# A change to a kernel

A Trainium2 kernel in Tile. Each change is traced through the code before it is run; then its result is given, and at the end why.

## The inputs

From the reference program:

~~~python
D_MODEL = 1024
BATCH = 1
SEQ = 1024
DEPTH = 1
D_MIX = D_MODEL
D_MLSTM = D_MIX // 2
N_MLSTM_HEADS = 4
MLSTM_HEAD_DIM = D_MLSTM // N_MLSTM_HEADS
D_NA = D_MIX - D_MLSTM
N_NA_HEADS = 8
NA_HEAD_DIM = D_NA // N_NA_HEADS
GRID_W = 64
WIN_H_MAX = 8
WIN_W = 16
CHUNK = 128
CONV_W = 3
N_GATE = 4 * N_MLSTM_HEADS
D_FF = 4 * D_MODEL
D_PLE = 256
RMS_EPS = 1e-6
SPLITS = (D_MLSTM, D_MLSTM, D_MLSTM, D_MLSTM, N_GATE, D_NA, D_NA, D_NA)
D_IN_PROJ = sum(SPLITS)
kernel_name = "hybrid_mlstm_natten_block"
_first_inputs = setup_inputs
_narrow_inputs = setup_inputs
~~~

The reference program's inputs, by name, type and shape:

~~~text
x: float32 [1, 1024, 1024]
p: float32 [1, 1, 1024, 256]
norm1_g: float32 [1, 1024]
w_in: float32 [1, 1024, 3600]
conv_w: float32 [1, 3, 1024]
conv_b: float32 [1, 1024]
gate_b: float32 [1, 16]
mlstm_norm_g: float32 [1, 4, 128]
q_norm_g: float32 [1, 8, 64]
k_norm_g: float32 [1, 8, 64]
rpb: float32 [1, 8, 15, 31]
w_out: float32 [1, 1024, 1024]
norm2_g: float32 [1, 1024]
w_ff1: float32 [1, 1024, 4096]
w_ff2: float32 [1, 4096, 1024]
ple_norm_g: float32 [1, 1024]
w_ple_gate: float32 [1, 1024, 1024]
w_ple_up: float32 [1, 256, 1024]
~~~

## The kernel

This version passes the check below. Parts that the changes do not touch are left out, as marked.

~~~python
import numpy as np
import concourse.bacc as _bacc
import concourse.bass as bass
import concourse.tile as tile
from concourse import mybir
from concourse._compat import with_exitstack
from concourse.bass_utils import run_bass_kernel_spmd
F32 = mybir.dt.float32
F32R = mybir.dt.float32r
AF = mybir.ActivationFunctionType
ALU = mybir.AluOpType
PSUM = bass.MemoryType.PSUM
DRAM = bass.MemoryType.DRAM
P = 128
T = 1024
D = 1024
KT = 8
NFILL = 1
NB0 = 3
LAG = 3
FINI = 2
TBJ = (0, 2, 4, 6)
MKEEP = 0
ORD = ('m0', 'n0', 'm1', 'n1', 'm2', 'm3', 'n2', 'n3')
GMC = (0, 2, 3, 4, 5)
FF = 4096
NEG = -1.0e30
EPS = 1e-6
KC0 = (0, 8, 24, 40)
KW = (24, 32, 32, 24)
V_G1, V_G2, V_G3, V_CW, V_CB, V_QG, V_KG = 0, 8, 16, 24, 48, 56, 60
NVEC = 64
C_ID, C_TF, C_TB, C_MF, C_MB, C_BLK, C_CM = 0, 128, 256, 384, 512, 640, 768
NCON = 768 + sum(KW)
@with_exitstack
def tile_block(ctx, tc, xT, pT, w_in, w_out, w_ff1, w_ff2, w_gate, w_up, vecs, gate_b, ng, rpbp, con,
# ... lines 37 to 39 left out
    V, S, G, TE = nc.vector, nc.scalar, nc.gpsimd, nc.tensor
    def dump(name, ap):
        if name in dbg:
            nc.sync.dma_start(dbg[name], ap)
    cp = ctx.enter_context(tc.tile_pool(name="cp", bufs=1))
    big = ctx.enter_context(tc.tile_pool(name="big", bufs=1))
    wp_ctx = tc.tile_pool(name="wp", bufs=2)
    wp = wp_ctx.__enter__()
    dr = ctx.enter_context(tc.tile_pool(name="dr", bufs=1, space=DRAM))
    pmm = ctx.enter_context(tc.tile_pool(name="pmm", bufs=3, space=PSUM))
    def utile(name):
        return big.tile([P, T], F32R, tag="u", bufs=16, name=name)
    def utile32(name):
        return big.tile([P, T], F32, tag="u", bufs=16, name=name)
    def htile(name):
        return big.tile([P, T], F32, tag="h", bufs=8, name=name)
    def mmps(name):
        return pmm.tile([P, 512], F32, tag="mm", name=name)
    vec = cp.tile([P, NVEC], F32, name="vec")
    x_raw = {}
    def vcol(off, j):
        return vec[:, off + j : off + j + 1]
    cn = cp.tile([P, NCON], F32, name="cn")
    ident = cn[:, C_ID : C_ID + P]
    blk = cn[:, C_BLK : C_BLK + P]
    ones = cp.tile([P, P], F32, name="ones")
    V.memset(ones, 1.0)
    epsc = cp.tile([P, 1], F32, name="epsc")
    V.memset(epsc, EPS)
    mhalf = cp.tile([P, 64], F32, name="mhalf")
    V.memset(mhalf, -0.5)
    qgs = cp.tile([P, 4], F32, name="qgs")
    Rb = cp.tile([P, T], F32, name="Rb")
    vd = dr.tile([T, 512], F32, name="vd")
    ogd = dr.tile([T, 512], F32, name="ogd")
    nvd = dr.tile([T, 512], F32, name="nvd")
    qnd = [dr.tile([P, T], F32, name=f"qnd{t}") for t in range(8)]
    upd = [dr.tile([P, T], F32, name=f"upd{e}") for e in range(8)]
    mqd = [dr.tile([P, T], F32, name=f"mqd{t}") for t in range(8)]
    zd = [dr.tile([P, FF // 256, T], F32, name=f"zd{i}") for i in range(3)]
    zd.append(dr.tile([P, FF // 256, 512], F32, name="zd3"))
    Md = dr.tile([P, P], F32, name="Md")
    rnd = [dr.tile([16, P], F32, name=f"rnd{t}") for t in range(8)]
    tabI = [dr.tile([P, 15 * KW[cb]], F32, name=f"tabI{cb}") for cb in range(4)]
    tabU = [dr.tile([P, 15 * KW[cb]], F32, name=f"tabU{cb}") for cb in range(4)]
    last_lo, t_last = [None], [None, None]
    def split(pool, raw, n, tag, name, bufs=None, act_hi=True, lo_eng=None):
        hi = pool.tile([P, n], F32R, tag=tag + "h", name=name + "h", bufs=bufs)
        lo = pool.tile([P, n], F32R, tag=tag + "l", name=name + "l", bufs=bufs)
        if act_hi:
            S.activation(hi, raw, AF.Copy)
        else:
            V.tensor_copy(hi, raw)
        last_lo[0] = (lo_eng or V).tensor_tensor(lo, raw, hi.bitcast(F32), op=ALU.subtract).ins
        return hi, lo
    def load_w(src, kt, n, name, pool=None, tag="w", act_hi=True):
        pool = pool or wp
        raw = pool.tile([P, kt * n], F32, tag=tag + "r", name=name + "r", bufs=3)
        nc.sync.dma_start(raw.rearrange("p (k n) -> p k n", n=n), src)
        hi, lo = split(pool, raw, kt * n, tag, name, act_hi=act_hi)
        v = lambda t: t.rearrange("p (k n) -> p k n", n=n)
        return v(hi), v(lo)
    def wview(w, k0, k1, c0, c1):
        return w[k0 * P : k1 * P, c0:c1].rearrange("(k p) n -> p k n", p=P)
    def passes(ahi, alo, bhi, blo):
        return ((ahi, bhi), (ahi, blo), (alo, bhi))
    def sumsq_to_rstd(acc, cols, name):
        n = len(cols)
        ps = mmps(name + "ps")
        for i in range(n):
            TE.matmul(ps[:, i : i + 1], acc[:, i * P : (i + 1) * P], ones[:, 0:1], start=True, stop=True)
        ms = cp.tile([P, KT], F32, tag="ms", name=name + "ms", bufs=2)
        V.tensor_scalar(ms[:, :n], ps[:, :n], 1.0 / D, EPS, op0=ALU.mult, op1=ALU.add)
        rs = cp.tile([P, KT], F32, tag="rs", name=name + "rs", bufs=2)
        G.tensor_tensor(rs[:, :n], ms[:, :n], mhalf[:, :n], op=ALU.pow)
        return rs
    def bcast_rstd(rs, cols, name, ps_=None):
        for i0 in range(0, len(cols), 4):
            pr = (ps_ or mmps)(f"{name}R{i0}")
            for i in range(i0, i0 + 4):
                TE.matmul(pr[:, (i - i0) * P : (i - i0 + 1) * P], rs[:, i : i + 1].broadcast_to([P, P]), ident,
                          start=True, stop=True)
            S.activation(Rb[:, cols[i0] * P : (cols[i0] + 4) * P], pr, AF.Copy)
    def sw_blocks(j, h1, h2, g1, g2, ta, tb, alloc, B, own):
        def block(nm, src, g):
            hi, lo = alloc(nm, j)
            if g is None:
                t_last[1] = S.activation(hi, src, AF.Copy).ins
                t_last[0] = V.tensor_tensor(lo, src, hi.bitcast(F32), op=ALU.subtract).ins
            else:
                S.activation(hi, src, AF.Copy, scale=g)
                V.scalar_tensor_tensor(lo, src, g, hi.bitcast(F32), op0=ALU.mult, op1=ALU.subtract)
            B[nm, j] = hi, lo
# ... lines 133 to 137 left out
        S.activation(t3, b12, AF.Copy, scale=g1)
        V.scalar_tensor_tensor(t3, b22, g2, t3, op0=ALU.mult, op1=ALU.subtract)
        V.scalar_tensor_tensor(t2, b11, g1, t3, op0=ALU.mult, op1=ALU.add)
# ... lines 141 to 143 left out
        G.tensor_tensor(d1, b12, b11, op=ALU.subtract)
        block("t3", t3, None)
        block("t1", d1, g1)
        V.scalar_tensor_tensor(t4, b21, g2, t2, op0=ALU.mult, op1=ALU.subtract)
        block("t4", t4, None)
    def sw_prep(nm, srcs, s1, E_):
        raw = []
        for f in range(2):
            r = wp.tile([P, T], F32, tag="wr", name=f"{nm}_{f}r", bufs=3)
            nc.sync.dma_start(r.rearrange("p (k n) -> p k n", n=P), srcs[f])
            raw.append(r)
        a11, a12, a21, a22 = raw[0][:, 0:512], raw[0][:, 512:], raw[1][:, 0:512], raw[1][:, 512:]
        w = {}
        def put(t_, n, names, x_):
            hi, lo = split(wp, t_, n, "w", f"{nm}_{x_}")
            v = lambda y_: y_.rearrange("p (s k n) -> p s k n", k=4, n=P)
            for i, y_ in enumerate(names):
                w[y_] = v(hi)[:, i], v(lo)[:, i]
        put(raw[0], T, ("11", "12"), "a")
        E_.tensor_tensor(s1, a21, a22, op=ALU.add)
        E_.tensor_tensor(a21, a11, a21, op=ALU.subtract)
        E_.tensor_tensor(a11, s1, a11, op=ALU.subtract)
        E_.tensor_tensor(a12, a12, a11, op=ALU.subtract)
        put(raw[0], T, ("s2", "s4"), "b")
        put(raw[1], T, ("s3", "22"), "c")
        w["ins"] = last_lo[0]
        put(s1, 512, ("s1",), "d")
        return w
    def sw_prods(nm, w, B, z, part, ps_):
        def prod(an, bn):
            ps = ps_(f"{nm}_{an}_{bn}")
            for j in range(4):
                for i, (x_, y_) in enumerate(passes(w[an][0][:, j], w[an][1][:, j], *B[bn, j])):
                    TE.matmul(ps, x_, y_, start=j == 0 and i == 0, stop=j == 3 and i == 2)
            return ps
        add = lambda o, a, b: V.tensor_tensor(o, a, b, op=ALU.add)
# ... lines 180 to 192 left out
    def ps_mix(pool, tag):
        def ps_(name):
            nps[0] += 1
            return mmps(name) if nps[0] % 8 in (5, 6, 7) else pool.tile([P, 512], F32, tag=tag, name=name)
        return ps_
    uhi, ulo = [], []
    gates = cp.tile([P, KT, 16], F32, name="gates")
    gk = {n: cp.tile([P, 64], F32, name=n) for n in ("aa", "MP", "wpv", "wj", "enm")}
    pj_ctx = tc.tile_pool(name="pj", bufs=2)
    pj = pj_ctx.__enter__()
    ngb = pj.tile([P, 512], F32, name="ngb", bufs=1)
    gbb = pj.tile([P, 16], F32, name="gbb", bufs=1)
    m0p_ctx = tc.tile_pool(name="m0p", bufs=5, space=PSUM)
    m0p = m0p_ctx.__enter__()
    def tok_proj(c0, nm, evac, steps=None):
        ws = [load_w(wview(w_in, k, k + 4, c0, c0 + 256), 4, 256, f"{nm}_{k}") for k in (0, 4)]
        return (steps or tok_steps)(ws, nm, evac)
    def tok_steps(ws, nm, evac):
        for j in range(KT):
            js = slice(j * P, (j + 1) * P)
            ps = mmps(f"{nm}p{j}")
            for k in range(KT):
                wh, wl = ws[k // 4]
                for i, (a, b) in enumerate(passes(uhi[k][:, js], ulo[k][:, js], wh[:, k % 4], wl[:, k % 4])):
                    TE.matmul(ps[:, :256], a, b, start=k == 0 and i == 0, stop=k == KT - 1 and i == 2)
            t_ = pj.tile([P, 256], F32, tag="B", name=f"{nm}t{j}", bufs=3)
            evac(t_, ps[:, :256], j)
            yield
    def tok_halves(ws, nm, evac):
        pss = [(mmps(f"{nm}p{j}") if j > 4 else m0p.tile([P, 512], F32, tag="m0", name=f"{nm}p{j}"))[:, :256] for j in range(KT)]
        for k in range(KT):
            wh, wl = ws[k // 4]
            for j in range(KT):
                js = slice(j * P, (j + 1) * P)
                ps = pss[j]
                for i, (a, b) in enumerate(passes(uhi[k][:, js], ulo[k][:, js], wh[:, k % 4], wl[:, k % 4])):
                    TE.matmul(ps, a, b, start=k == 0 and i == 0, stop=k == KT - 1 and i == 2)
                if k == KT - 1:
                    with tc.issue_after(t_last[1]):
                        evac(pj.tile([P, 256], F32, tag="B", name=f"{nm}t{j}", bufs=3), ps, j)
            yield
    def proj_o(q, steps=None):
        cs = slice(q * 256, (q + 1) * 256)
        def evac(t_, ps, j):
            S.activation(t_, ps, AF.Sigmoid, scale=rs1[:, j : j + 1])
            V.tensor_tensor(t_, t_, ngb[:, cs], op=ALU.mult)
            nc.sync.dma_start(ogd[j * P : (j + 1) * P, cs], t_)
        return tok_proj(1536 + q * 256, f"o{q}", evac, steps)
    def proj_nv(q):
        def evac(t_, ps, j):
            S.activation(t_, ps, AF.Copy, scale=rs1[:, j : j + 1])
            nc.sync.dma_start(nvd[j * P : (j + 1) * P, q * 256 : (q + 1) * 256], t_)
        return tok_proj(3088 + q * 256, f"nv{q}", evac)
    with tc.tile_pool(name="m0", bufs=2) as m0:
        acc = wp.tile([P, T], F32, tag="wl", name="acc")
        def tm_weights(g, interleave=None):
            n = 256 + 16 * (g == 0)
            hi = m0.tile([P, KT, n], F32R, tag="tmh", name=f"tm{g}h")
            lo = m0.tile([P, KT, n], F32R, tag="tml", name=f"tm{g}l")
            def put(ks, cs, raw):
                S.activation(hi[:, ks, cs], raw, AF.Copy)
                V.tensor_tensor(lo[:, ks, cs], raw, hi[:, ks, cs].bitcast(F32), op=ALU.subtract)
            for k in range(0, KT, 2):
                raw = wp.tile([P, 2, 256], F32, tag="wr", name=f"tm{g}r{k}", bufs=3)
                nc.sync.dma_start(raw, wview(w_in, k, k + 2, 1024 + 256 * g, 1280 + 256 * g))
                if interleave:
                    interleave(k)
                    interleave(k + 1)
                put(slice(k, k + 2), slice(0, 256), raw)
                if k == 0 and g == 0:
                    raw = wp.tile([P, KT, 16], F32, tag="wr", name="tmgr", bufs=3)
                    nc.sync.dma_start(raw, wview(w_in, 0, KT, 2048, 2064))
                    put(slice(0, KT), slice(256, 272), raw)
            return hi, lo
        def load_x(k):
            xr = wp.tile([P, T], F32, tag="wh", name=f"xr{k}")
            nc.scalar.dma_start(xr, xT[k * P : (k + 1) * P, :])
            h, l = utile(f"uh{k}"), utile(f"ul{k}")
            S.activation(h, xr, AF.Copy, scale=vcol(V_G1, k))
            V.scalar_tensor_tensor(l, xr, vcol(V_G1, k), h.bitcast(F32), op0=ALU.mult, op1=ALU.subtract)
            if k == 0:
                S.activation(acc, xr, AF.Square)
            else:
                sq = wp.tile([P, T], F32, tag="wl", name=f"sq{k}")
# ... lines 277 to 281 left out
        uph = m0.tile([P, 2, T], F32R, tag="tmh", name="uph")
        upl = m0.tile([P, 2, T], F32R, tag="tml", name="upl")
        for k in range(2):
            prw, urw = (wp.tile([P, T], F32, tag="wr", name=f"{nm}raw{k}", bufs=3) for nm in "pu")
            ph = m0.tile([P, T], F32R, tag="uph", name=f"p{k}h")
            pl = m0.tile([P, T], F32R, tag="upl", name=f"p{k}l")
# ... lines 288 to 297 left out
        for e in range(8):
            up = htile(f"up{e}")
            es = slice(e * P, (e + 1) * P)
            for hf in range(2):
                hs = slice(hf * 512, (hf + 1) * 512)
                ps = m0p.tile([P, 512], F32, tag="m0", name=f"up{e}_{hf}")
                for k in range(2):
                    (wh, wl), (ph, pl) = pu["u", k], pu["p", k]
                    for i, (a, b) in enumerate(passes(wh[:, es], wl[:, es], ph[:, hs], pl[:, hs])):
                        TE.matmul(ps, a, b, start=k == 0 and i == 0, stop=k == 1 and i == 2)
                S.activation(up[:, hs], ps, AF.Copy)
            ups.append(up)
        g0w = tm_weights(0, interleave=load_x)
        for e in range(8):
            nc.gpsimd.dma_start(upd[e], ups[e])
        nc.sync.dma_start(cn, con)
        nc.sync.dma_start(ngb, ng.broadcast_to([P, 512]))
        nc.sync.dma_start(gbb, gate_b.broadcast_to([P, 16]))
        tus = [htile(f"tus{i}") for i in range(2)]
        for t_ in tus:
            G.memset(t_[:, 0:1], 0.0)
        vo = [htile(f"vo{j}") for j in range(4)]
        vt = [vo[j // 2][:, (j % 2) * 512 : (j % 2 + 1) * 512] for j in range(KT)]
        def tm_mm(ps, n, k, w, j, first, last):
            js = slice(j * P, (j + 1) * P)
            for i, (a, b) in enumerate(passes(uhi[k][:, js], ulo[k][:, js], w[0][:, k], w[1][:, k])):
                TE.matmul(ps[:, :n], a, b, start=first and i == 0, stop=last and i == 2)
        def tm_evac(g, j, ps):
            r = rs1[:, j : j + 1]
            S.activation(vt[j][:, g * 256 : g * 256 + 256], ps[:, 0:256], AF.Copy, scale=r)
            if g == 0:
                V.scalar_tensor_tensor(gates[:, j, :], ps[:, 256:272], r, gbb, op0=ALU.mult, op1=ALU.add)
            else:
                nc.scalar.dma_start(vd[j * P : (j + 1) * P, :], vt[j])
        def tables(cb):
            kw = KW[cb]
            co = C_CM + sum(KW[:cb])
            tu = tus[cb // 2][:, (cb % 2) * 480 : (cb % 2) * 480 + 15 * kw].rearrange("p (a b) -> p a b", b=kw)
            c_off = KC0[cb] - 16 * cb + 8
            for h in range(8):
                src = bass.AP(rpbp.tensor, rpbp.offset + h * 15 * 47 + c_off, [[1, 16], [47, 15], [1, kw]])
                nc.scalar.dma_start(tu[h * 16 : (h + 1) * 16], src)
            V.tensor_tensor(tu, tu, cn[:, None, co : co + kw].broadcast_to([P, 15, kw]), op=ALU.add)
            nc.gpsimd.dma_start(tabU[cb], tu.rearrange("p a b -> p (a b)"))
            V.memset(tu[:, 0:3], NEG)
            V.memset(tu[:, 11:15], NEG)
            nc.gpsimd.dma_start(tabI[cb], tu.rearrange("p a b -> p (a b)"))
        pss = [m0p.tile([P, 512], F32, tag="m0", name=f"tmp0_{j}") for j in range(5)]
        pss += [mmps(f"tmp0_{j}") for j in (5, 6)]
        for k in range(KT):
            for j in range(7):
                tm_mm(pss[j], 272, k, g0w, j, k == 0, k == KT - 1)
        rs1 = sumsq_to_rstd(acc, range(KT), "n1")
        pss.append(mmps("tmp0_7"))
        for k in range(KT):
            tm_mm(pss[7], 272, k, g0w, 7, k == 0, k == KT - 1)
        g1w = tm_weights(1)
        for j in range(8):
            tm_evac(0, j, pss[j])
        bcast_rstd(rs1, range(KT), "n1", lambda n_: m0p.tile([P, 512], F32, tag="m0", name=n_))
        o0 = proj_o(0, tok_halves)
        for j in range(KT):
            ps = m0p.tile([P, 512], F32, tag="m0", name=f"tmp1_{j}")
            for k in range(KT):
                tm_mm(ps, 256, k, g1w, j, k == 0, k == KT - 1)
            tm_evac(1, j, ps)
            if j in TBJ:
                tables(TBJ.index(j))
        dump("rs1", rs1)
        dump("gates", gates)
    def run(it, n=None):
        for i, _ in enumerate(it):
            if n is not None and i == n - 1:
                return
    qk_m, na, B1 = {}, {}, {}
    with tc.tile_pool(name="pq", bufs=1) as pq:
        psq = ps_mix(m0p, "m0")
        def t_alloc(nm, j):
            t_ = pq.tile([P, 2, 512], F32R, tag="b", bufs=16, name=f"u{nm}_{j}")
            return t_[:, 0], t_[:, 1]
        def t_blocks(j):
            xs = []
            for s in range(2):
                k = j + 4 * s
                xs.append(htile(f"x{k}"))
                nc.sync.dma_start(xs[s], xT[k * P : (k + 1) * P, :])
                for h_ in range(2):
                    hs = slice(h_ * 512, (h_ + 1) * 512)
                    B1[f"{s + 1}{h_ + 1}", j] = uhi[k][:, hs], ulo[k][:, hs]
            sw_blocks(j, xs[0], xs[1], vcol(V_G1, j), vcol(V_G1, j + 4), htile(f"ta{j}"), htile(f"tb{j}"), t_alloc, B1, False)
        def qk_prep(c):
            pr, na_ = int(ORD[c][1]), ORD[c][0] == "n"
            cols = [(2064 if na_ else 0) + 512 * i + pr * P for i in range(2)]
            s1 = pq.tile([P, 512], F32, tag="s1", name=f"s1q_{c}") if c else s10
            return sw_prep(f"wq{c}", [wview(w_in, 0, 8, c0, c0 + P) for c0 in cols], s1, V if c == 0 else G)
        def finish_m(h, z, E_):
            for isk in range(2):
                t, r = 2 * h + isk, z[isk]
                E_.tensor_tensor(r, r, Rb, op=ALU.mult)
                ct = isk * 4 + h
                y = htile(f"mqk{t}")
                S.activation(y, r, AF.Identity, scale=vcol(V_CW, ct * 3 + 1), bias=vcol(V_CB, ct))
                V.scalar_tensor_tensor(y[:, 1:T], r[:, 0 : T - 1], vcol(V_CW, ct * 3), y[:, 1:T], op0=ALU.mult, op1=ALU.add)
                V.scalar_tensor_tensor(y[:, 0 : T - 1], r[:, 1:T], vcol(V_CW, ct * 3 + 2), y[:, 0 : T - 1], op0=ALU.mult, op1=ALU.add)
                S.activation(r, y, AF.Sigmoid)
                if isk:
                    S.activation(y, y, AF.Copy, scale=P ** -0.5)
                G.tensor_tensor(y, y, r, op=ALU.mult)
                if h >= MKEEP:
                    nc.scalar.dma_start(mqd[t], y)
                else:
                    qk_m[t] = y
        def finish_n(pr, z, E_):
            for isk in range(2):
                t, r = 2 * pr + isk, z[isk]
                E_.tensor_tensor(r, r, Rb, op=ALU.mult)
                nc.scalar.dma_start(qnd[t], r)
                sq = htile(f"nsq{t}")
                S.activation(sq, r, AF.Square)
                na[t] = sq
        def na_ssq(t):
            sq = na[t]
            pss = mmps(f"ns{t}")
            for c in range(8):
                TE.matmul(pss[:, c:16:8], sq[:, c * P : (c + 1) * P], blk[:, 0:P:64], start=True, stop=True)
            ms = cp.tile([P, 16], F32, tag="nms", name=f"nms{t}", bufs=2)
            V.tensor_scalar(ms, pss[:, 0:16], 1.0 / 64, EPS, op0=ALU.mult, op1=ALU.add)
            G.tensor_tensor(ms, ms, mhalf[:, 0:16], op=ALU.pow)
            na[t] = ms
        def na_store(t):
            pst = mmps(f"nt{t}")
            TE.transpose(pst[:16, 0:P], na[t], ident)
            rT = pj.tile([16, P], F32, tag="nrT", name=f"nrT{t}", bufs=1)
            V.tensor_copy(rT, pst[:16, 0:P])
            nc.sync.dma_start(rnd[t], rT)
        def gate_math():
            sc_ = htile("gsc")
            g5 = gates.rearrange("p c (d t h) -> p d t h c", d=2, t=2)
            lf = sc_[0:P, 0:64].rearrange("p (d h c) -> p d h c", d=2, h=4)
            ab = sc_[0:P, 64:128].rearrange("p (d h c) -> p d h c", d=2, h=4)
# ... lines 438 to 441 left out
            V.scalar_tensor_tensor(ab, lf, -1.0, lf, op0=ALU.mult, op1=ALU.max)
            S.activation(ab, ab, AF.Exp, scale=-1.0)
            V.tensor_scalar(wv_, ab, 1.0, None, op0=ALU.add)
            V.reciprocal(rc_.rearrange("p d h c -> p (d h c)"), wv_.rearrange("p d h c -> p (d h c)"))
# ... lines 446 to 484 left out
            MP = gk["MP"]
# ... lines 486 to 498 left out
            MW = sc_[0:P, 896:1024]
# ... lines 500 to 508 left out
            V.tensor_tensor(enm, bcum, Mt, op=ALU.add)
            S.activation(enm, enm, AF.Exp, scale=-1.0)
            V.tensor_tensor(MW[:, 64:128], MP, Mt, op=ALU.subtract)
            S.activation(MW[:, 64:128], MW[:, 64:128], AF.Exp)
            yield
            gps4 = mmps("gps4")
            TE.transpose(gps4[:, 0:P], MW, ident)
            MT_ = pj.tile([P, P], F32, name="MT_", bufs=1)
            V.tensor_copy(MT_, gps4[:, 0:P])
# ... lines 518 to 522 left out
        s10 = htile("s1q_0")[:, 0:512]
        for j in range(4):
            t_blocks(j)
        run(o0, 4)
        w = qk_prep(0)
        run(o0)
        gm = gate_math()
        zs = {}
        def finish_qk(c):
            (finish_m if ORD[c][0] == "m" else finish_n)(int(ORD[c][1]), zs.pop(c), G if c < 7 else V)
        todo = []
        for c in range(8):
            z = zs[c] = htile(f"zq{c}"), htile(f"zk{c}")
            sw_prods(f"q{c}", w, B1, z, 0, psq)
            if c:
                with tc.issue_after(w["ins"]):
                    finish_qk(c - 1)
            if c in GMC:
                next(gm, None)
            if c > 1 and ORD[c - 2][0] == "n":
                t = 2 * int(ORD[c - 2][1])
                na_ssq(t)
                todo.append(t)
            sw_prods(f"q{c}", w, B1, z, 1, psq)
            if c > 1 and ORD[c - 2][0] == "n":
                na_ssq(t + 1)
                todo.append(t + 1)
# ... lines 550 to 554 left out
        finish_qk(7)
# ... lines 556 to 558 left out
    m1p_ctx = tc.tile_pool(name="m1p", bufs=1, space=PSUM)
    m1p = m1p_ctx.__enter__()
    with tc.tile_pool(name="m1", bufs=2) as m1:
        heads = {}
        def mlstm_front(h):
            for t in (2 * h, 2 * h + 1):
                if t not in qk_m:
                    qk_m[t] = htile(f"mq{t}")
                    nc.sync.dma_start(qk_m[t], mqd[t])
            q, k = qk_m[2 * h], qk_m[2 * h + 1]
            y = htile(f"y{h}")
            G.memset(y[:, 0:1], 0.0)
            cs = lambda c: slice(c * P, (c + 1) * P)
            vh = m1.tile([P, 8, 130], F32, tag="vh", name=f"vh{h}")
            nc.sync.dma_start(vh[:, :, 0:P], vd[:, cs(h)].rearrange("(c p) e -> p c e", p=P))
            G.memset(vh[:, :, P:130], 1.0)
            Es, qw = [], []
            for d_ in range(2):
                o = d_ * 32 + h * 8
                row = lambda r_: Md[r_ : r_ + 8, :].rearrange("c l -> (c l)")[None, :].broadcast_to([P, T])
                mb = m1.tile([P, 8, P], F32, tag="mb", name=f"mb{h}_{d_}", bufs=4)
                mbf = mb.rearrange("p c l -> p (c l)")
                nc.sync.dma_start(mbf, row(o))
                w = m1.tile([P, 8, P], F32, tag="qw", name=f"qw{h}_{d_}", bufs=4)
                wf = w.rearrange("p c l -> p (c l)")
                nc.sync.dma_start(wf, row(64 + o))
                msk = cn[:, C_MB : C_MB + P] if d_ else cn[:, C_MF : C_MF + P]
                (G if h else V).tensor_tensor(mb, mb, msk[:, None, :].broadcast_to([P, 8, P]), op=ALU.add)
                for c in range(8):
                    S.activation(mb[:, c], mb[:, c], AF.Exp, scale=-1.0, bias=aa[:, o + c : o + c + 1])
                V.tensor_tensor(wf, wf, q, op=ALU.mult)
                Es.append(mb)
                qw.append(w)
            heads[h] = y, vh, Es, qw, q, k
        def mlstm_front2(h):
            y, vh, Es, qw, q, k = heads[h]
            cs = lambda c: slice(c * P, (c + 1) * P)
            kt = m1.tile([P, 8, P], F32, tag="kt", name=f"kt{h}")
            for g in range(2):
                pt = m1p.tile([P, 4, P], F32, tag="t", name=f"pt{h}_{g}")
                for c in range(4):
                    TE.transpose(pt[:, c], k[:, cs(4 * g + c)], ident)
                S.activation(kt[:, 4 * g : 4 * g + 4], pt, AF.Copy)
                pS = m1p.tile([P, 4, P], F32, tag="s", name=f"pS{h}_{g}")
                for c in range(4):
                    TE.matmul(pS[:, c], k[:, cs(4 * g + c)], q[:, cs(4 * g + c)], start=True, stop=True)
                for d_ in range(2):
                    e = Es[d_][:, 4 * g : 4 * g + 4]
                    V.tensor_tensor(e, pS, e, op=ALU.mult)
            heads[h] = y, vh, Es, qw, kt
        def mlstm_sweeps(h):
            y, vh, Es, qw, kt = heads.pop(h)
            hh = m1.tile([P, 8, P], F32, tag="hh", name=f"hh{h}", bufs=2)
            ms = m1.tile([P, 8], F32, tag="hms", name=f"hms{h}")
            st = [None, None]
            seen = set()
            for i in range(8):
                if i == FINI and h:
                    with tc.issue_after(pe_last.ins), tc.issue_after(dve_last.ins):
                        mlstm_finish(h - 1)
                for d_ in range(2):
                    o = d_ * 32 + h * 8
                    c = 7 - i if d_ else i
                    C = st[d_]
                    col = slice(o + c, o + c + 1)
                    num = m1p.tile([P, 129], F32, tag="num", name=f"num{h}_{d_}_{c}", bufs=2)
                    if i:
                        TE.matmul(num, qw[d_][:, c], C, start=True, stop=False)
                    pe_last = TE.matmul(num, Es[d_][:, c], vh[:, c, 0:129], start=i == 0, stop=True)
                    if i < 7:
                        wv = m1.tile([P, 129], F32, tag="wv", name=f"wv{h}_{d_}_{c}", bufs=3)
                        G.tensor_scalar(wv, vh[:, c, 0:129], wj[:, col], 1.0, op0=ALU.mult, op1=ALU.mult)
                        kv = m1p.tile([P, 129], F32, tag="kv", name=f"kv{h}_{d_}_{c}", bufs=1)
                        TE.matmul(kv, kt[:, c], wv, start=True, stop=True)
                        Cn = m1.tile([P, 129], F32, tag="C", name=f"C{h}_{d_}_{c}", bufs=4)
                        if i:
                            V.scalar_tensor_tensor(Cn, C, wpv[:, col], kv, op0=ALU.mult, op1=ALU.add)
                        else:
                            V.tensor_copy(Cn, kv)
                        st[d_] = Cn
                    den = m1.tile([P, 2], F32, tag="den", name=f"den{h}_{d_}_{c}", bufs=4)
                    V.tensor_tensor(den[:, 0:1], num[:, P : P + 1], enm[:, col], op=ALU.max)
                    V.scalar_tensor_tensor(den[:, 0:1], num[:, P : P + 1], -1.0, den[:, 0:1], op0=ALU.mult, op1=ALU.max)
                    dve_last = V.reciprocal(den[:, 1:2], den[:, 0:1])
                    if c not in seen:
                        seen.add(c)
                        S.activation(hh[:, c], num[:, 0:P], AF.Copy, scale=den[:, 1:2])
                    else:
                        V.scalar_tensor_tensor(hh[:, c], num[:, 0:P], den[:, 1:2], hh[:, c], op0=ALU.mult, op1=ALU.add)
                        sq = m1.tile([P, P], F32, tag="hsq", name=f"hsq{h}_{c}", bufs=2)
                        S.activation(sq, hh[:, c], AF.Square, accum_out=ms[:, c : c + 1])
            V.tensor_scalar(ms, ms, 1.0 / P, EPS, op0=ALU.mult, op1=ALU.add)
            rs = m1.tile([P, 8], F32, tag="hrs", name=f"hrs{h}")
            G.tensor_tensor(rs, ms, mhalf[:, 0:8], op=ALU.pow)
            heads[-1 - h] = y, rs, hh
        def mlstm_finish(h):
            y, rs, hh = heads.pop(-1 - h)
            ogs = m1.tile([P, 8, P], F32, tag="ogs", name=f"ogs{h}", bufs=1)
            nc.sync.dma_start(ogs, ogd[:, h * P : (h + 1) * P].rearrange("(c p) e -> p c e", p=P))
            for g in range(2):
                pt = m1p.tile([P, 4, P], F32, tag="t", name=f"py{h}_{g}")
                for c in range(4 * g, 4 * g + 4):
                    V.scalar_tensor_tensor(hh[:, c], hh[:, c], rs[:, c : c + 1], ogs[:, c], op0=ALU.mult, op1=ALU.mult)
                    TE.transpose(pt[:, c - 4 * g], hh[:, c], ident)
                S.activation(y[:, g * 512 : (g + 1) * 512], pt.rearrange("p c l -> p (c l)"), AF.Copy)
            y_m.append(y)
            dump(f"y{h}", y)
        mlstm_front(0)
        nv0 = proj_nv(0)
        run(nv0, 4)
        na_ssq(4)
        run(nv0)
        mlstm_front2(0)
        na_ssq(5)
        mlstm_front(1)
        o1 = proj_o(1)
        for h in range(4):
# ... lines 676 to 679 left out
            if h < 3:
                mlstm_front2(h + 1)
                run(o1, 3)
# ... lines 683 to 695 left out
    with tc.tile_pool(name="m2", bufs=2) as m2, tc.tile_pool(name="m2p", bufs=2, space=PSUM) as m2p:
# ... lines 697 to 703 left out
        def load_vw(pr):
            vw = m2.tile([P, 4, 4, P], F32, tag="vw", name=f"vw{pr}")
            for cb in range(4):
                kw = KW[cb]
                for rc in range(4):
                    nc.sync.dma_start(vw[0 : 4 * kw, rc, cb, :],
                                      nv3[rc * 4 : rc * 4 + 4, KC0[cb] : KC0[cb] + kw, pr * P : (pr + 1) * P])
            return vw
        def unit_order(t_, rb):
            v = t_.rearrange("p (b r c i) -> p b c r i", b=2, r=8, c=4)[:, rb]
            return v[:, :, ::-1, ::-1]
# ... lines 715 to 717 left out
        TQ = (nc.sync, nc.gpsimd)
        def natten_pair(pr):
            vw = load_vw(pr)
            qr = m2.tile([P, T], F32, tag="nraw", name=f"qr{pr}")
            kr = m2.tile([P, T], F32, tag="nraw", name=f"kr{pr}")
            for t, raw in ((2 * pr, qr), (2 * pr + 1, kr)):
                nc.sync.dma_start(raw, qnd[t])
                rb_ = m2.tile([P, T], F32, tag="nrn", name=f"nrb{t}", bufs=1)
# ... lines 726 to 728 left out
            kh = m2.tile([P, T], F32R, tag="kh", name=f"kh{pr}", bufs=1)
            kl = m2.tile([P, T], F32R, tag="kl", name=f"kl{pr}", bufs=1)
            qh = m2.tile([P, 8, P], F32R, tag="qh", name=f"qh{pr}", bufs=1)
            ql = m2.tile([P, 8, P], F32R, tag="ql", name=f"ql{pr}", bufs=1)
# ... lines 733 to 740 left out
            for rb in range(2):
                pv = m2p.tile([P, 4, P], F32, tag="pv", name=f"pv{pr}_{rb}", bufs=1)
                for cb in range(4):
# ... lines 744 to 746 left out
                    tab = m2.tile([P, 2, 384], F32, tag="tab", name=f"tab{pr}_{u}", bufs=3)
# ... lines 748 to 756 left out
                    for s in range(2):
                        hp = slice(64 * s, 64 * s + 64)
                        sc = m2p.tile([P, 12, kw], F32, tag="sc", name=f"sc{pr}_{u}_{s}")
# ... lines 760 to 763 left out
                        st = m2.tile([P, 4], F32, tag="st", name=f"st{pr}_{u}_{s}", bufs=4)
# ... lines 765 to 769 left out
                        pt = m2p.tile([P, 3, P], F32, tag="pt", name=f"pt{pr}_{u}_{s}")
                        for j in range(3):
                            TE.transpose(pt[: 4 * kw, j], pb[:, j * 4 * kw : (j + 1) * 4 * kw], ident)
                        pT = m2.tile([P, 3, P], F32, tag="pT", name=f"pT{pr}_{u}_{s}", bufs=2)
# ... lines 774 to 789 left out
        def out_proj(k0, k1):
            nk = k1 - k0
            for e0 in range(0, 8, 2):
                wh, wl = load_w(wview(w_out, k0, k1, e0 * P, (e0 + 2) * P), nk, 2 * P, f"wo{k0}_{e0}")
                for e in (e0, e0 + 1):
                    hres.append(htile(f"h{e}"))
                    nc.sync.dma_start(hres[e], xT[e * P : (e + 1) * P, :])
                    ec = slice((e - e0) * P, (e - e0 + 1) * P)
                    for half in range(2):
                        out_part(e, half, k0, wh[:, :, ec], wl[:, :, ec], mmps)
        def out_part(e, half, k0, wh, wl, ps_):
            nk = wh.shape[1]
            hs = slice(half * 512, (half + 1) * 512)
            ps = ps_(f"op{k0}_{e}_{half}")
            for k in range(nk):
                for i, (a, b) in enumerate(passes(wh[:, k], wl[:, k], yhi[k0 + k][:, hs], ylo[k0 + k][:, hs])):
                    TE.matmul(ps, a, b, start=k == 0 and i == 0, stop=k == nk - 1 and i == 2)
            V.tensor_tensor(hres[e][:, hs], hres[e][:, hs], ps, op=ALU.add)
        def out_w(j, k0, k1):
            nk = k1 - k0
            raw = wp.tile([P, 2, nk, P], F32, tag="wr", name=f"wo{k0}_{j}r", bufs=3)
            for s in range(2):
                e = j + 4 * s
                nc.sync.dma_start(raw[:, s], wview(w_out, k0, k1, e * P, (e + 1) * P))
            wh, wl = split(wp, raw.rearrange("p s k n -> p (s k n)"), 2 * nk * P, "w", f"wo{k0}_{j}")
            v = lambda t_: t_.rearrange("p (s k n) -> p s k n", s=2, n=P)
            return v(wh), v(wl)
        def out_pair(j, k0, w, ps_):
            for s in range(2):
                for half in range(2):
                    out_part(j + 4 * s, half, k0, w[0][:, s], w[1][:, s], ps_)
# ... lines 821 to 829 left out
    NC_ = FF // 256
    NB = 17
    ffp_ctx = tc.tile_pool(name="ffp", bufs=5, space=PSUM)
    ffp = ffp_ctx.__enter__()
    ps_ = ps_mix(ffp, "ff")
    with tc.tile_pool(name="ff1", bufs=1) as ff1:
        B = {}
        acc2 = utile32("acc2")
        def sq_acc(acc, src, name):
            sq = utile32(name)
            S.activation(sq, src, AF.Square)
            G.tensor_tensor(acc, acc, sq, op=ALU.add)
        def b_alloc(nm, j):
            if len(B) < NB:
                t_ = ff1.tile([P, 2, 512], F32R, tag="b", bufs=NB, name=f"b{nm}_{j}")
            else:
                t_ = utile(f"b{nm}_{j}").rearrange("p (a b) -> p a b", a=2)
            return t_[:, 0], t_[:, 1]
        def blocks(j):
            h1, h2 = hres[j], hres[j + 4]
            sw_blocks(j, h1, h2, vcol(V_G2, j), vcol(V_G2, j + 4), utile32(f"ta{j}_"), utile32(f"tb{j}_"), b_alloc, B, True)
            for i, t_ in enumerate((h1, h2)):
                if j == 0 and i == 0:
                    S.activation(acc2, t_, AF.Square)
                else:
                    sq_acc(acc2, t_, f"sq2_{j}_{i}")
        def prep(c):
            s1 = ff1.tile([P, 512], F32, tag="s1", name=f"s1_{c}")
            return sw_prep(f"w1_{c}", [wview(w_ff1, 0, 8, (2 * c + f) * P, (2 * c + f + 1) * P) for f in range(2)],
                           s1, V if c == 0 else G)
        def ff2_early(c):
            return zsplit(utile32(f"zr2_{c}"), utile(f"zh2_{c}"), utile(f"zl2_{c}"), zd[2][:, c]), w2_blocks(2, c)
        zt = {}
        sk, dv = {}, []
        def w2raw(i, c, rows, e0, e1, pool, tag, bufs):
            raw = pool.tile([P, T], F32, tag=tag, name=f"w2r{i}_{c}", bufs=bufs)
            n = e1 - e0
            for s, f in enumerate(rows):
                nc.sync.dma_start(raw[:, s * n : (s + 1) * n], w_ff2[f * P : (f + 1) * P, e0:e1])
            return raw
        def w2_blocks(i, c):
            wr = wp, "wr", 3
            if i == 0:
# ... lines 873 to 881 left out
                hl = wp.tile([P, T], F32R, tag="wh", name=f"w2h0_{c}"), wp.tile([P, T], F32R, tag="wl", name=f"w2l0_{c}")
# ... lines 883 to 893 left out
            return split(wp, src, T, "w", f"w2_{i}_{c}")
        def zsplit(raw, hi, lo, src):
            nc.sync.dma_start(raw, src)
            S.activation(hi, raw, AF.Copy)
            dv.append(V.tensor_tensor(lo, raw, hi.bitcast(F32), op=ALU.subtract).ins)
            return hi, lo
        def products(c, w, part):
            if part == 0:
                zt[c] = utile32(f"z{c}_0"), utile32(f"z{c}_1")
            sw_prods(f"p{c}", w, B, zt[c], part, ps_)
# ... lines 904 to 911 left out
            def put(i, s, src):
                nc.scalar.dma_start(zd[i][:, c, s * 512 : (s + 1) * 512], src)
# ... lines 914 to 950 left out
    with tc.tile_pool(name="ff2", bufs=2) as ff2:
        acc3, hg3 = {}, {}
        ADD = {"P1": ((0, 0), (0, 1), (1, 0), (1, 1)), "P2": ((0, 0),), "P3": ((0, 1),), "P4": ((1, 0),),
               "P5": ((0, 1), (1, 1)), "P6": ((0, 1), (1, 0), (1, 1)), "P7": ((1, 0), (1, 1))}
        def zload(i, c):
            t_ = [ff2.tile([P, T], dt, tag=x_, name=f"{x_}{i}_{c}") for x_, dt in (("zr", F32), ("zh", F32R), ("zl", F32R))]
            return zsplit(*t_, zd[i][:, 2 * c : 2 * c + 2].rearrange("p c t -> p (c t)") if i == 3 else zd[i][:, c])
        def step(i, c):
            with tc.issue_after(dv[-LAG]):
                return zload(i, c), w2_blocks(i, c)
        ev = []
        def ff2_sweep(i, nxt, names, ops, between, nadd):
# ... lines 963 to 979 left out
            for k, n in enumerate(names):
                for e in range(4):
                    src = ps[n, e]
                    if len(ADD[n]) > 1:
                        src = ff2.tile([P, 512], F32, tag=("gp", "up", "sq", "acc")[e], name=f"ev{n}_{e}")
# ... lines 985 to 990 left out
        def add_h(t, r, e, src):
            o = hres[4 * r + e][:, t * 512 : (t + 1) * 512]
            V.tensor_tensor(o, o, src, op=ALU.add)
        def norm_half(hf, e0=0, e1=8):
            hs = slice(hf * 512, (hf + 1) * 512)
            if e0 == 0:
                acc3[hf] = ff2.tile([P, 512], F32, tag="acc", name=f"acc3_{hf}")
            for e in range(e0, e1):
# ... lines 999 to 1005 left out
                else:
                    sq = ff2.tile([P, 512], F32, tag="sq", name=f"sq3_{hf}_{e}")
# ... lines 1008 to 1010 left out
        def gate_w(e):
            src, nm = wview(w_gate, 0, 8, e * P, (e + 1) * P), f"wg{e}"
            raw = wp.tile([P, T], F32, tag="wr", name=nm + "r", bufs=3)
            nc.sync.dma_start(raw.rearrange("p (k n) -> p k n", n=P), src)
            hl = split(wp, raw, T, "w", nm) if e < 2 else split(ff2, raw, T, "z", nm) if e < 4 else split(ff2, raw, T, "g", nm, bufs=4)
            gw[e] = [t_.rearrange("p (k n) -> p k n", n=P) for t_ in hl]
        def gate_mm(e, hf):
            ps = ps_(f"g{hf}_{e}")
            for k in range(KT):
                b = hg3[hf, k]
                for i, (x_, y_) in enumerate(passes(gw[e][0][:, k], gw[e][1][:, k], b[:, 0], b[:, 1])):
                    TE.matmul(ps, x_, y_, start=k == 0 and i == 0, stop=k == KT - 1 and i == 2)
            return ps
        def gate_evac(e, hf, ps):
            hs = slice(hf * 512, (hf + 1) * 512)
            up = ff2.tile([P, 512], F32, tag="up", name=f"up{hf}_{e}")
            nc.sync.dma_start(up, upd[e][:, hs])
            t_ = ff2.tile([P, 512], F32, tag="gp", name=f"gp{hf}_{e}")
            V.tensor_tensor(t_, ps, Rb[:, hs], op=ALU.mult)
            S.activation(t_, t_, AF.Sigmoid)
            V.tensor_tensor(t_, t_, up, op=ALU.mult)
            V.tensor_tensor(hres[e][:, hs], hres[e][:, hs], t_, op=ALU.add)
            nc.sync.dma_start(outT[e * P : (e + 1) * P, hs], hres[e][:, hs])
        GE = (4, 5, 6, 7, 2, 3, 0, 1)
# ... lines 1035 to 1073 left out
    for cb in range(4):
# ... lines 1075 to 1080 left out
def _pack(x, p, norm1_g, w_in, conv_w, conv_b, gate_b, mlstm_norm_g, q_norm_g, k_norm_g, rpb,
# ... lines 1082 to 1088 left out
    C = np.ascontiguousarray
# ... lines 1090 to 1096 left out
def kernel(**inputs):
    arrays = _pack(**inputs)
    nc = _bacc.Bacc("TRN2", target_bir_lowering=False, num_devices=1)
    aps = [
        nc.dram_tensor(n, v.shape, mybir.dt.from_np(v.dtype), kind="ExternalInput").ap()
        for n, v in arrays.items()
    ]
    outT = nc.dram_tensor("outT", (D, T), F32, kind="ExternalOutput").ap()
    with tile.TileContext(nc) as tc:
        tile_block(tc, *aps, outT)
    r = run_bass_kernel_spmd(nc, [arrays], core_ids=[0])
    return np.ascontiguousarray(r.results[0]["outT"].T)[None]
~~~

## The check

Each version is built for the chip and then run in the instruction-level simulator with its race detector on. The run must end, and the outputs must be finite and agree with the reference within bounds. A version can fail by a data race, a semaphore race, a deadlock, NaN or inf, wrong values, a read of memory that it has not written, or a refusal by the build. The simulator fills memory that was never written with NaN and refuses most reads of bytes that still belong to an earlier tile. Tile gives a tile its slot at its first write; tiles of one tag take their slots in the order in which the code first writes them, while other ready work may be reordered; a deadlock over slots is found when the kernel is built. The race detector takes semaphore waits and drains, with what follows from them, as order. Queue order serves between TensorE's matmuls and transposes, except in the row-tile case below; on another engine it does not order a compute instruction's write after an earlier compute instruction's read, whatever the distance. It also counts as data races, when nothing orders them, two engines on one PSUM bank and 32-partition quadrant, reads included; two matmuls from different row tiles of one tiling mode into one bank and quadrant; and two Pool instructions in which different Q7 cores both read or both write the same 16 partitions, the cores being counted from each operand's start partition. A wait on an engine's compute instruction covers its earlier compute instructions. Most reads of SBUF or PSUM bytes last written under another tensor's name are refused, padding included.

## Change 1, to the kernel above

~~~diff
--- before.py
+++ after.py
@@ -19,7 +19,7 @@
 NB0 = 3
 LAG = 3
 FINI = 2
-TBJ = (0, 2, 4, 6)
+TBC = (2, 4)
 MKEEP = 0
 ORD = ('m0', 'n0', 'm1', 'n1', 'm2', 'm3', 'n2', 'n3')
 GMC = (0, 2, 3, 4, 5)
@@ -228,8 +228,7 @@
                 for i, (a, b) in enumerate(passes(uhi[k][:, js], ulo[k][:, js], wh[:, k % 4], wl[:, k % 4])):
                     TE.matmul(ps, a, b, start=k == 0 and i == 0, stop=k == KT - 1 and i == 2)
                 if k == KT - 1:
-                    with tc.issue_after(t_last[1]):
-                        evac(pj.tile([P, 256], F32, tag="B", name=f"{nm}t{j}", bufs=3), ps, j)
+                    evac(pj.tile([P, 256], F32, tag="B", name=f"{nm}t{j}", bufs=3), ps, j)
             yield
     def proj_o(q, steps=None):
         cs = slice(q * 256, (q + 1) * 256)
@@ -245,22 +244,20 @@
         return tok_proj(3088 + q * 256, f"nv{q}", evac)
     with tc.tile_pool(name="m0", bufs=2) as m0:
         acc = wp.tile([P, T], F32, tag="wl", name="acc")
-        def tm_weights(g, interleave=None):
-            n = 256 + 16 * (g == 0)
-            hi = m0.tile([P, KT, n], F32R, tag="tmh", name=f"tm{g}h")
-            lo = m0.tile([P, KT, n], F32R, tag="tml", name=f"tm{g}l")
+        def g0_weights(interleave):
+            hi = m0.tile([P, KT, 272], F32R, tag="tmh", name="g0h")
+            lo = m0.tile([P, KT, 272], F32R, tag="tml", name="g0l")
             def put(ks, cs, raw):
                 S.activation(hi[:, ks, cs], raw, AF.Copy)
                 V.tensor_tensor(lo[:, ks, cs], raw, hi[:, ks, cs].bitcast(F32), op=ALU.subtract)
             for k in range(0, KT, 2):
-                raw = wp.tile([P, 2, 256], F32, tag="wr", name=f"tm{g}r{k}", bufs=3)
-                nc.sync.dma_start(raw, wview(w_in, k, k + 2, 1024 + 256 * g, 1280 + 256 * g))
-                if interleave:
-                    interleave(k)
-                    interleave(k + 1)
+                raw = wp.tile([P, 2, 256], F32, tag="wr", name=f"g0r{k}", bufs=3)
+                nc.sync.dma_start(raw, wview(w_in, k, k + 2, 1024, 1280))
+                interleave(k)
+                interleave(k + 1)
                 put(slice(k, k + 2), slice(0, 256), raw)
-                if k == 0 and g == 0:
-                    raw = wp.tile([P, KT, 16], F32, tag="wr", name="tmgr", bufs=3)
+                if k == 0:
+                    raw = wp.tile([P, KT, 16], F32, tag="wr", name="g0rg", bufs=3)
                     nc.sync.dma_start(raw, wview(w_in, 0, KT, 2048, 2064))
                     put(slice(0, KT), slice(256, 272), raw)
             return hi, lo
@@ -307,62 +304,34 @@
                         TE.matmul(ps, a, b, start=k == 0 and i == 0, stop=k == 1 and i == 2)
                 S.activation(up[:, hs], ps, AF.Copy)
             ups.append(up)
-        g0w = tm_weights(0, interleave=load_x)
+        g0w = g0_weights(load_x)
         for e in range(8):
             nc.gpsimd.dma_start(upd[e], ups[e])
         nc.sync.dma_start(cn, con)
         nc.sync.dma_start(ngb, ng.broadcast_to([P, 512]))
         nc.sync.dma_start(gbb, gate_b.broadcast_to([P, 16]))
-        tus = [htile(f"tus{i}") for i in range(2)]
-        for t_ in tus:
-            G.memset(t_[:, 0:1], 0.0)
-        vo = [htile(f"vo{j}") for j in range(4)]
-        vt = [vo[j // 2][:, (j % 2) * 512 : (j % 2 + 1) * 512] for j in range(KT)]
-        def tm_mm(ps, n, k, w, j, first, last):
+        def g0_mm(ps, k, j):
             js = slice(j * P, (j + 1) * P)
-            for i, (a, b) in enumerate(passes(uhi[k][:, js], ulo[k][:, js], w[0][:, k], w[1][:, k])):
-                TE.matmul(ps[:, :n], a, b, start=first and i == 0, stop=last and i == 2)
-        def tm_evac(g, j, ps):
-            r = rs1[:, j : j + 1]
-            S.activation(vt[j][:, g * 256 : g * 256 + 256], ps[:, 0:256], AF.Copy, scale=r)
-            if g == 0:
-                V.scalar_tensor_tensor(gates[:, j, :], ps[:, 256:272], r, gbb, op0=ALU.mult, op1=ALU.add)
-            else:
-                nc.scalar.dma_start(vd[j * P : (j + 1) * P, :], vt[j])
-        def tables(cb):
-            kw = KW[cb]
-            co = C_CM + sum(KW[:cb])
-            tu = tus[cb // 2][:, (cb % 2) * 480 : (cb % 2) * 480 + 15 * kw].rearrange("p (a b) -> p a b", b=kw)
-            c_off = KC0[cb] - 16 * cb + 8
-            for h in range(8):
-                src = bass.AP(rpbp.tensor, rpbp.offset + h * 15 * 47 + c_off, [[1, 16], [47, 15], [1, kw]])
-                nc.scalar.dma_start(tu[h * 16 : (h + 1) * 16], src)
-            V.tensor_tensor(tu, tu, cn[:, None, co : co + kw].broadcast_to([P, 15, kw]), op=ALU.add)
-            nc.gpsimd.dma_start(tabU[cb], tu.rearrange("p a b -> p (a b)"))
-            V.memset(tu[:, 0:3], NEG)
-            V.memset(tu[:, 11:15], NEG)
-            nc.gpsimd.dma_start(tabI[cb], tu.rearrange("p a b -> p (a b)"))
+            for i, (a, b) in enumerate(passes(uhi[k][:, js], ulo[k][:, js], g0w[0][:, k], g0w[1][:, k])):
+                TE.matmul(ps[:, :272], a, b, start=k == 0 and i == 0, stop=k == KT - 1 and i == 2)
+        def v_evac(q):
+            def evac(t_, ps, j):
+                S.activation(t_, ps, AF.Copy, scale=rs1[:, j : j + 1])
+                nc.sync.dma_start(vd[j * P : (j + 1) * P, q * 256 : (q + 1) * 256], t_)
+            return evac
         pss = [m0p.tile([P, 512], F32, tag="m0", name=f"tmp0_{j}") for j in range(5)]
         pss += [mmps(f"tmp0_{j}") for j in (5, 6)]
         for k in range(KT):
             for j in range(7):
-                tm_mm(pss[j], 272, k, g0w, j, k == 0, k == KT - 1)
+                g0_mm(pss[j], k, j)
         rs1 = sumsq_to_rstd(acc, range(KT), "n1")
         pss.append(mmps("tmp0_7"))
         for k in range(KT):
-            tm_mm(pss[7], 272, k, g0w, 7, k == 0, k == KT - 1)
-        g1w = tm_weights(1)
+            g0_mm(pss[7], k, 7)
+        v1 = tok_proj(1280, "v1", v_evac(1), tok_halves)
         for j in range(8):
-            tm_evac(0, j, pss[j])
-        bcast_rstd(rs1, range(KT), "n1", lambda n_: m0p.tile([P, 512], F32, tag="m0", name=n_))
-        o0 = proj_o(0, tok_halves)
-        for j in range(KT):
-            ps = m0p.tile([P, 512], F32, tag="m0", name=f"tmp1_{j}")
-            for k in range(KT):
-                tm_mm(ps, 256, k, g1w, j, k == 0, k == KT - 1)
-            tm_evac(1, j, ps)
-            if j in TBJ:
-                tables(TBJ.index(j))
+            v_evac(0)(pj.tile([P, 256], F32, tag="B", name=f"v0t{j}", bufs=3), pss[j][:, :256], j)
+            V.scalar_tensor_tensor(gates[:, j, :], pss[j][:, 256:272], rs1[:, j : j + 1], gbb, op0=ALU.mult, op1=ALU.add)
         dump("rs1", rs1)
         dump("gates", gates)
     def run(it, n=None):
@@ -388,7 +357,7 @@
         def qk_prep(c):
             pr, na_ = int(ORD[c][1]), ORD[c][0] == "n"
             cols = [(2064 if na_ else 0) + 512 * i + pr * P for i in range(2)]
-            s1 = pq.tile([P, 512], F32, tag="s1", name=f"s1q_{c}") if c else s10
+            s1 = pq.tile([P, 512], F32, tag="s1", name=f"s1q_{c}")
             return sw_prep(f"wq{c}", [wview(w_in, 0, 8, c0, c0 + P) for c0 in cols], s1, V if c == 0 else G)
         def finish_m(h, z, E_):
             for isk in range(2):
@@ -430,6 +399,23 @@
             rT = pj.tile([16, P], F32, tag="nrT", name=f"nrT{t}", bufs=1)
             V.tensor_copy(rT, pst[:16, 0:P])
             nc.sync.dma_start(rnd[t], rT)
+        def tables(tp):
+            tus = htile(f"tus{tp}")
+            G.memset(tus[:, 0:1], 0.0)
+            for cb in (2 * tp, 2 * tp + 1):
+                table(cb, tus[:, (cb % 2) * 480 : (cb % 2) * 480 + 15 * KW[cb]].rearrange("p (a b) -> p a b", b=KW[cb]))
+        def table(cb, tu):
+            kw = KW[cb]
+            co = C_CM + sum(KW[:cb])
+            c_off = KC0[cb] - 16 * cb + 8
+            for h in range(8):
+                src = bass.AP(rpbp.tensor, rpbp.offset + h * 15 * 47 + c_off, [[1, 16], [47, 15], [1, kw]])
+                nc.scalar.dma_start(tu[h * 16 : (h + 1) * 16], src)
+            V.tensor_tensor(tu, tu, cn[:, None, co : co + kw].broadcast_to([P, 15, kw]), op=ALU.add)
+            nc.gpsimd.dma_start(tabU[cb], tu.rearrange("p a b -> p (a b)"))
+            V.memset(tu[:, 0:3], NEG)
+            V.memset(tu[:, 11:15], NEG)
+            nc.gpsimd.dma_start(tabI[cb], tu.rearrange("p a b -> p (a b)"))
         def gate_math():
             sc_ = htile("gsc")
             g5 = gates.rearrange("p c (d t h) -> p d t h c", d=2, t=2)
@@ -520,12 +506,12 @@
             dump("Mt", Mt)
             dump("MP", MP)
             dump("bcum", bcum)
-        s10 = htile("s1q_0")[:, 0:512]
+        run(v1, 4)
         for j in range(4):
             t_blocks(j)
-        run(o0, 4)
         w = qk_prep(0)
-        run(o0)
+        bcast_rstd(rs1, range(KT), "n1")
+        run(v1)
         gm = gate_math()
         zs = {}
         def finish_qk(c):
@@ -552,6 +538,8 @@
                 na_store(todo.pop(0))
             if c + 1 < 8:
                 w = qk_prep(c + 1)
+            if c in TBC:
+                tables(TBC.index(c))
         finish_qk(7)
     m0p_ctx.__exit__(None, None, None)
     y_m = []
@@ -671,6 +659,7 @@
         mlstm_front2(0)
         na_ssq(5)
         mlstm_front(1)
+        o0 = proj_o(0)
         o1 = proj_o(1)
         for h in range(4):
             mlstm_sweeps(h)
@@ -679,7 +668,7 @@
                 na_ssq(7)
             if h < 3:
                 mlstm_front2(h + 1)
-                run(o1, 3)
+                run(o0) if h == 0 else run(o1, 5) if h == 1 else run(o1)
             if h < 2:
                 mlstm_front(h + 2)
             if h == 1:
~~~

### Trace

1. The diff in order.
 - `TBJ` goes and `TBC = (2, 4)` arrives.
 - `tok_halves` evacuates without `tc.issue_after(t_last[1])`.
 - `tm_weights` becomes `g0_weights` (m0 tags `tmh`, `tml`; wp tag `wr`).
 - `vo`, `vt` and `s10` leave tag `h`. `tm_evac` is replaced by `v_evac` (pj tag `B`, DRAM `vd`).
 - The second v half becomes `v1`, through `tok_proj` and `tok_halves` (five `m0` banks, three `mm` banks).
 - `s1q_0` moves to pq tag `s1`.
 - `tables`/`table` move to the end of c=2 and c=4, with one `h` tile each.
 - `run(v1, 4)` precedes `t_blocks`; `bcast_rstd` moves between `qk_prep(0)` and `run(v1)`, on `mm`.
 - `o0` moves into the m1 phase; `run(o1, 3)` becomes a three-way choice.

2. v columns. Group 0 loads `wview(w_in, k, k + 2, 1024, 1280)` plus 16 gate columns 2048..2064, and `v_evac(0)` writes `vd` columns 0:256. `tok_proj(1280, ...)` loads 1280..1536 and `v_evac(1)` writes 256:512. j=0 gives rows 0:128, j=7 rows 896:1024. All of `vd` is covered in code order before `mlstm_front(0)` reads `vd[:, cs(h)]`. The scale is `rs1[:, j : j + 1]` in both halves, and the closure runs only after `rs1` is bound.

3. Group 0 evacuation. ScalarE reads `pss[j][:, :256]` and VectorE reads `pss[j][:, 256:272]`, one bank and all quadrants. The Trainium skill's PSUM page makes even two reads collide there. Both accesses go through the same tile, and Tile serializes two engines on one bank of a tensor, so a semaphore lies between them.

4. `mm` slots in group 0: tmp0_5, tmp0_6, n1ps fill three. tmp0_7 needs one back. n1ps is freed after `V.tensor_scalar(ms, ...)`, which needs only `acc` and `ones`. The fourth tile gets that slot.

5. wp slots for v1. `wl` has two slots: `acc` and the sq tiles use them. v1_0l takes the sq slot; v1_4l waits for `acc`, read last by the n1 matmuls, earlier in the code. Raw tiles in `wr` hold 4 KiB each, as that tag already does elsewhere.

6. Does `bcast_rstd` deadlock? At `run(v1, 4)`, `tok_halves` takes m0 for j=0..4 and mm for j=5,6,7, so all three `mm` slots hold open accumulators with k=0..3 done. Then `pr = mmps("n1R0")` wants a fourth, whose release is the evacuation at k=7, later in the code. A cycle requires v1's remainder to need n1R0 or a later `mm` tile. Matmuls k=4..7 read `uhi`, `ulo` and `ws[1]`, and write the banks already held; the evacuation writes a `B` tile and a DMA. None reads `Rb`, and no new `mm` tile is first written there. The remainder is ready work and may be placed ahead of the n1R0 matmul. After it two slots go to n1R0 and n1R4. No cycle.

7. Can v1's remainder be held by another tag? `qk_prep(0)` first writes `wh`/`wl` for parts a to d. Part a takes v1_0's slot, free after k=3; part b takes v1_4's, free after k=7; parts c and d wait for a and b, which sw_prods (partly left out) consumes. v1_4 itself was written before. `B` has three slots, each released by its store into `vd`, which waits on nothing else. sw_prods comes after n1R in `mm` order, and n1R does not depend on it. Closed.

8. `Rb` is first read in `finish_m` at c=1, after `bcast_rstd` in code. `ident` in `cn` is loaded by `nc.sync.dma_start(cn, con)` earlier. `finish_m(0)` therefore sees written bytes.

9. Tag `h`, eight slots. After c=2: `gsc`, zq2, zk2, nsq0, nsq1 make five, and tus0 is the sixth. At c=3, zq3 and zk3 make eight, then `finish_qk(2)` wants y tiles. tus0 is released after its own DMAs, adds and memsets, none of which needs an `h` tile or a product. nsq0 and nsq1 go through `na_ssq`, which needs no `h` tile. At c=4 the same count holds with nsq2, nsq3 and tus1. Before `gsc`, `t_blocks` uses four tiles a trip and `s1q_0` no longer takes one. The internals of sw_blocks are partly left out but unchanged. No cycle over `h` appears.

10. Table writes. `G.memset(tus[:, 0:1], 0.0)` claims the slot; the DMAs write 8×16 partitions, columns 0..360 and 480..960 for tp=0 (0..480 and 480..840 for tp=1). Every element read by the add comes from those DMAs. The later memsets of NEG overwrite bytes that the `tabU` store reads; Tile tracks that write after read. The stores `tabU[cb]`, `tabI[cb]` for cb=0..3 are all reached: c=2 gives 0,1 and c=4 gives 2,3. GpSimd touches only SBUF and DRAM here.

11. `s1q_0` in pq `s1`, one slot of 2 KiB that already existed for c≥1. s1q_1 waits until `put(s1, 512, ("s1",), "d")` has read s1q_0. That put's slots come from products of c=0, and nothing there needs s1q_1.

12. `o0` in m1. `o0` loads two weight pairs, then `o1` wants two more from two slots; o1's wait for o0's matmuls. `run(o0)` at h=0 consumes all eight steps on `mmps` and needs nothing of o1. Then `run(o1, 5)` at h=1 does j=0..4, and `run(o1)` at h=2 does j=5..7. Lines 683 to 695 are left out; o1 ended at h=2 before as well, with three steps a trip.

13. Is `ogd` written before it is read? `mlstm_finish(0)` runs inside sweeps of h=1 and reads columns 0:128; `mlstm_finish(1)` in h=2 reads 128:256. Both belong to `o0`, complete at h=0. `mlstm_finish(2)` in h=3 reads 256:384, from `o1`, complete at h=2. `ngb` and `rs1` are still alive, as proj_o(1) uses them in the same place.

14. The removed `issue_after` was an ordering edge on ScalarE only; the data waits of the evacuation come from the PSUM and `B` tiles. Banks in m1 remain 3 + 5 = 8. The removed names do not recur in the printed lines.

15. Weighing. No fault was followed to a failure. The riskiest new access is the n1R0 first write into a full `mm` tag; it closes because v1's remaining `TE.matmul(ps, a, b, ...)` and its evacuation need nothing behind it. Remaining doubt is slot scheduling at that point and in tag `h`. The forecast is a pass.

Verdict before the run: it passes the check (chance of passing: 86 in 100).

### Result

The version passed the check.

## Why change 1 passed

A near version produced NaN or inf:

~~~text
NonfiniteError: ogd_80 has 49152 nan elements, 37.5%
~~~

From that version to this one:

~~~diff
--- before.py
+++ after.py
@@ -669,5 +669,5 @@
             if h < 3:
                 mlstm_front2(h + 1)
-                run(o0, 5) if h == 0 else (run(o0), run(o1, 3)) if h == 1 else run(o1)
+                run(o0) if h == 0 else run(o1, 5) if h == 1 else run(o1)
             if h < 2:
                 mlstm_front(h + 2)
~~~

The near version's run shows where this change could most easily break. Moving `o0 = proj_o(0)` into the m1 phase leaves `run(o0)` as the only writer of `ogd` columns 0:256.

The first reader is `mlstm_finish(0)`, called inside `mlstm_sweeps(1)` at `i == FINI`. It loads `ogd[:, h * P : (h + 1) * P]`, which is all 1024 rows of columns 0:128.

The near version ran `run(o0, 5)` at h == 0, so steps j = 0..4 had written rows 0:640. The rest of `o0` was traced only after `mlstm_sweeps(1)`. Rows 640:1024 were unwritten: 384 × 128 = 49152 of 131072 elements, 37.5%. The message gives exactly these numbers for `ogd_80`. It does not name the reader, but the only printed load of `ogd` is the one in `mlstm_finish`, and of its printed calls only that for head 0 comes before the rows it loads are written.

Here `run(o0) if h == 0` finishes all eight steps before `mlstm_sweeps(1)`. `run(o1, 5)` at h == 1 and `run(o1)` at h == 2 finish `o1` before `mlstm_sweeps(3)`, where `mlstm_finish(2)` reads columns 256:384.

The deciding rule comes from Tile's tracking of accesses and from the check: Tile orders a read only after writes traced before it, and never-written memory holds NaN in the simulator. The near version on a chip: not run.

The trace in hindsight. Step 13 decided it: `ogd` columns 0:128 are read in the sweeps of h=1 and are complete at h=0, the very point where the near version failed. Step 12 has one slip: "with three steps a trip" is wrong for the old `run(o1, 3)`, since eight steps went 3, 3 and 2. The end at h=2 is right.

Step 15 named n1R0 in the full `mm` tag as the riskiest access. The pass settles that slot doubt and the one over tag `h`, since a deadlock would have appeared in the build.

Steps 7 and 9 leaned on partly left-out sw_prods and sw_blocks. Step 12 noted lines 683 to 695, and the last `mlstm_finish` is not in print either.

To carry over. When a generator's steps are spread over loop trips, count how many have run before the first reader in traced order, and compare the rows they wrote with the rows that reader loads.
